# A change to a kernel

A Trainium2 kernel in Tile. Each change is traced through the code before it is run; then its result is given, and at the end why.

## The inputs

From the reference program:

~~~python
D_MODEL = 1024
BATCH = 1
SEQ = 1024
DEPTH = 1
GRID_W = 64
NA_HEAD_DIM = 64
NA_WIDTH = D_MODEL // 2
NA_HEADS = NA_WIDTH // NA_HEAD_DIM
NA_WIN_H = 8
NA_WIN_W = 16
GLA_HEADS = 4
GLA_KEY_WIDTH = D_MODEL // 4
GLA_VAL_WIDTH = D_MODEL // 2
GLA_DK = GLA_KEY_WIDTH // GLA_HEADS
GLA_DV = GLA_VAL_WIDTH // GLA_HEADS
GLA_GATE_RANK = 16
GLA_GATE_TAU = 16.0
GLA_CHUNK = 64
D_FF = 2816
ALPHA = (2 * DEPTH) ** 0.25
BETA = (8 * DEPTH) ** -0.25
LN_EPS = 1e-5
RMS_EPS = 1e-6
IN_SIZES = (NA_WIDTH, NA_WIDTH, NA_WIDTH,
            GLA_KEY_WIDTH, GLA_KEY_WIDTH,
            GLA_VAL_WIDTH, GLA_VAL_WIDTH,
            GLA_GATE_RANK, GLA_GATE_RANK,
            D_MODEL, D_MODEL)
N_IN = 3 * NA_WIDTH + 2 * GLA_KEY_WIDTH + 2 * GLA_VAL_WIDTH + 2 * GLA_GATE_RANK + 2 * D_MODEL
kernel_name = "hybrid_na_gla_macaron_deepnorm"
_drawn_inputs = setup_inputs
def setup_inputs(seed: int = 0) -> dict:
    key = jax.random.key(seed)
    ks = jax.random.split(key, 24)
    L, D, F = DEPTH, D_MODEL, D_FF
    nrm = lambda k, shape, scale: jax.random.normal(k, shape, jnp.float32) * scale
    col_scale = jnp.concatenate([jnp.full((sz,), BETA if i in (2, 5) else 1.0, jnp.float32)
                                 for i, sz in enumerate(IN_SIZES)])
    return {
        "x": nrm(ks[0], (BATCH, SEQ, D), 1.0),
        "ffn1_w_gate": nrm(ks[1], (L, D, F), D ** -0.5),
        "ffn1_w_up": nrm(ks[2], (L, D, F), D ** -0.5),
        "ffn1_w_down": nrm(ks[3], (L, F, D), BETA * F ** -0.5),
        "ln1_g": 1.0 + nrm(ks[4], (L, D), 0.02),
        "ln1_b": nrm(ks[5], (L, D), 0.02),
        "w_in": nrm(ks[6], (L, D, N_IN), D ** -0.5) * col_scale,
        "na_rpb": nrm(ks[7], (L, NA_HEADS, 2 * NA_WIN_H - 1, 2 * NA_WIN_W - 1), 0.02),
        "gla_w_dec2": nrm(ks[8], (L, 2, GLA_GATE_RANK, GLA_KEY_WIDTH), GLA_GATE_RANK ** -0.5),
        "gla_b_dec": nrm(ks[9], (L, 2, GLA_KEY_WIDTH), 0.01),
        "gla_norm_g": 1.0 + nrm(ks[10], (L, GLA_DV), 0.02),
        "w_branch_na": nrm(ks[11], (L, NA_WIDTH, D), NA_WIDTH ** -0.5),
        "w_branch_gla": nrm(ks[12], (L, GLA_VAL_WIDTH, D), GLA_VAL_WIDTH ** -0.5),
        "w_out": nrm(ks[13], (L, D, D), BETA * D ** -0.5),
        "ln2_g": 1.0 + nrm(ks[14], (L, D), 0.02),
        "ln2_b": nrm(ks[15], (L, D), 0.02),
        "ffn2_w_gate": nrm(ks[16], (L, D, F), D ** -0.5),
        "ffn2_w_up": nrm(ks[17], (L, D, F), D ** -0.5),
        "ffn2_w_down": nrm(ks[18], (L, F, D), BETA * F ** -0.5),
        "ln3_g": 1.0 + nrm(ks[19], (L, D), 0.02),
        "ln3_b": nrm(ks[20], (L, D), 0.02),
    }
def setup_inputs(seed=0):
    import zlib
    import numpy as np
    out = dict(_drawn_inputs(seed))
    spreads = {}
    factors = {'ln1_g': 2.734,
     'na_rpb': 200.0,
     'gla_w_dec2': 3.431,
     'gla_b_dec': 50.86,
     'gla_norm_g': 21.801,
     'ln2_g': 2.842,
     'ln2_b': 2.844,
     'ln3_g': 22.753,
     'ln3_b': 23.683,
     'ln1_b': 3.271}
    for name, (base, spread) in spreads.items():
        noise = np.random.default_rng([zlib.crc32(name.encode()), seed]).standard_normal(out[name].shape)
        drawn = base * np.exp(spread * noise) if base else spread * noise
        out[name] = __import__('jax').numpy.asarray(drawn.astype(out[name].dtype))
    for name, factor in factors.items():
        out[name] = (out[name] * factor).astype(out[name].dtype)
    return out
~~~

## The kernel

This version passes the check below. Parts that the changes do not touch are left out, as marked.

~~~python
from contextlib import ExitStack
import numpy as np
import concourse.bass as bass
import concourse.tile as tile
from concourse import mybir
from concourse._compat import with_exitstack
F32 = mybir.dt.float32
F32R = mybir.dt.float32r
U32 = mybir.dt.uint32
AF = mybir.ActivationFunctionType
ALU = mybir.AluOpType
AX = mybir.AxisListType
PSUM = bass.MemoryType.PSUM
DRAM = bass.MemoryType.DRAM
P = 128
D = 1024
S = 1024
KD = D // P
HF = 512
FT = 22
BLOCKS = ((0, 6), (6, 6), (12, 6), (18, 4))
ALPHA = float(np.float32(2.0 ** 0.25))
# ... lines 23 to 29 stand in the diff
BOFF = (0, 288, 288, 672)
NBIAS = 960
@with_exitstack
def hybrid_layer(ctx, tc, xT, wg1, wu1, wd1, wg2, wu2, wd2, wcol, wnv, wgv, wdl, wgate,
                 wbr, wout, lnp, bias, dec2, bdec, ng, ident_d, masks_d, outT):
    nc = tc.nc
    def pool(stack, name, bufs=1, space=None):
        kw = dict(name=name, bufs=bufs)
        if space is not None:
            kw["space"] = space
        if space is not DRAM:
            kw["reuse_waits"] = "tile"
        return stack.enter_context(tc.tile_pool(**kw))
    cpool = pool(ctx, "cpool")
# ... lines 44 to 49 stand in the diff
    dram = pool(ctx, "dram", 1, DRAM)
    uid = [0]
    def nm(s):
        uid[0] += 1
        return f"{s}_{uid[0]}"
    def const(shape, dt, src, name):
        t = cpool.tile(shape, dt, tag=name, name=name)
        nc.sync.dma_start(t, src)
        return t
    def load_w(src, n, resident=False):
        raw = wpool.tile([P, n], F32, tag="raw", name=nm("raw"), bufs=2)
        if resident:
            wh, wl = xpool.tile([P, n], F32R, tag="x", name=nm("wh")), \
                xpool.tile([P, n], F32R, tag="x", name=nm("wl"))
        else:
            wh = wpool.tile([P, n], F32R, tag="wh", name=nm("wh"))
            wl = wpool.tile([P, n], F32R, tag="wl", name=nm("wl"))
        with tc.high_priority(offset=HOIST):
            nc.sync.dma_start(raw, src)
            nc.scalar.activation(wh, raw, AF.Copy)
            nc.vector.tensor_tensor(wl, raw, wh.bitcast(F32), ALU.subtract)
        return wh, wl
    def mm_steps(ps, w, rhs):
        wh, wl = w
        m = ps.shape[0]
        n = len(rhs)
        for k in range(n):
            xh, xl = rhs[k]
            a = wh[:, k * m:(k + 1) * m]
# ... lines 79 to 88 stand in the diff
        nc.scalar.activation(hi, src, AF.Copy)
        nc.vector.tensor_tensor(lo, src, hi.bitcast(F32), ALU.subtract)
    def xtile(s):
        return xpool.tile([P, HF], F32R, tag="x", name=nm(s))
    def atile(dt=F32):
        return apool.tile([P, HF], dt, tag="a", name=nm("a"))
    x = [[None, None] for _ in range(KD)]
    first = load_w(wg1[0], D)
    for h in range(2):
        for k in range(KD):
            raw = atile()
            nc.sync.dma_start(raw, xT[k, :, h * HF:(h + 1) * HF])
            hi, lo = xtile("xh"), xtile("xl")
            split(raw, hi, lo)
            x[k][h] = (hi, lo)
    ident = const([P, P], F32, ident_d, "ident")
    lnt = const([P, 48], F32, lnp, "lnp")
    ones = cpool.tile([P, P], F32, tag="ones", name="ones")
# ... lines 107 to 185 stand in the diff
            nc.scalar.activation(hi, y, AF.Copy)
# ... lines 187 to 283 stand in the diff
            h, c = t // 4, (t % 4) * P
            ps = dps()
            for k in range(KD):
                xh, xl = x1[k][h]
                wh, wl = wq[k // 2]
                o = (k % 2) * HF
                a, b = xh[:, c:c + P], xl[:, c:c + P]
# ... lines 291 to 297 stand in the diff
    def spill(src, m, dst, scale=1.0):
        w = load_w(src, KD * m)
        for h in range(2):
            ps = dps((m, HF))
            yield from mm_steps(ps, w, x1h[h])
# ... lines 303 to 319 stand in the diff
    o_na = [[None, None] for _ in range(4)]
    blk = lambda t: t.rearrange("p (r b c) -> p b r c", r=8, b=4)
    unblk = lambda t: t.rearrange("p (b r c) -> p r b c", r=8, b=4)
    grid = lambda t: t.rearrange("p (r c) -> p r c", c=64)
    pair = {}
    def qk_pair(p):
        wq = load_w(wcol[p], D)
        wk = load_w(wcol[4 + p], D)
        k2 = [npool.tile([P, S], F32R, tag="k2", name=nm("k2"), bufs=4) for _ in range(2)]
        kl = npool.tile([P, S], F32R, tag="kl", name=nm("kl"), bufs=2)
        vp = npool.tile([P, 16, P], F32, tag="vp", name=nm("vp"), bufs=2)
# ... lines 331 to 337 left out
        for h in range(2):
            hs = slice(h * HF, (h + 1) * HF)
            pq = dps()
            yield from mm_steps(pq, wq, [(blk(hi), blk(lo)) for hi, lo in x1h[h]])
            sides = []
            for hh in range(2):
                a, o = slice(64 * hh, 64 * hh + 64), slice(64 - 64 * hh, 128 - 64 * hh)
                t = npool.tile([P, HF], F32R, tag="q2", name=nm("q2"), bufs=4)
                q2[hh][h] = t
                sides.append((hh, a, o))
                nc.scalar.activation(t[a], pq[a], AF.Copy, scale=0.125)
                nc.vector.scalar_tensor_tensor(t[o], pq[a], 0.125, t[a].bitcast(F32),
                                               ALU.mult, ALU.subtract)
            pk = dps()
            yield from mm_steps(pk, wk, x1h[h])
            for hh, a, o in sides:
                nc.scalar.activation(k2[hh][a, hs], pk[a], AF.Copy)
                nc.vector.tensor_copy(k2[hh][o, hs], pk[a])
                nc.vector.tensor_tensor(kl[a, hs], pk[a], k2[hh][a, hs].bitcast(F32),
                                        ALU.subtract)
    na_e, na_t, na_b, na_o = {}, {}, {}, {}
    def na_idx(i):
        return i // 16, (i // 8) % 2, (i // 4) % 2, i % 4
    def na_scores(i):
# ... lines 362 to 368 stand in the diff
        a = slice(64 * hh, 64 * hh + 64)
        w, c0 = COLW[b], COL0[b]
        nk = 12 * w
        ka = (slice(4 * rb, 4 * rb + 12), slice(c0, c0 + w))
        qa = slice(P * b, P * b + P)
        s = aux.tile([P, 384], F32, tag="s", name=nm("s"), bufs=2)
        nc.tensor.matmul(s[:, :nk], q2[hh][rb][:, qa], grid(k2[hh])[:, ka[0], ka[1]],
                         start=True, stop=False)
        nc.tensor.matmul(s[:, :nk], q2[hh][rb][a, qa], grid(kl)[a, ka[0], ka[1]],
                         start=False, stop=True)
        e = npool.tile([P, 384], F32, tag="e", name=nm("e"), bufs=3)
        sm = npool.tile([P, 4], F32, tag="sm", name=nm("sm"), bufs=4)
        nc.vector.tensor_tensor_reduce(e[:, :nk], s[:, :nk], bt[:, BOFF[b]:BOFF[b] + nk], -1.0,
                                       3.0e38, ALU.add, ALU.min, sm[:, 0:1])
        nc.scalar.activation(e[:, :nk], e[:, :nk], AF.Exp, bias=sm[:, 0:1], scale=-1.0,
                             accum_out=sm[:, 1:2])
        nc.vector.reciprocal(sm[:, 2:3], sm[:, 1:2])
        nc.vector.tensor_scalar(e[:, :nk], e[:, :nk], sm[:, 2:3], None, ALU.mult)
        na_e[i] = e
    def na_transpose(i):
        w = COLW[i % 4]
        e = na_e.pop(i)
        pt = aux.tile([P, 384], F32, tag="pt", name=nm("pt"), bufs=1)
        for g in range(3):
            nc.tensor.transpose(pt[:4 * w, g * P:(g + 1) * P], e[:, 4 * w * g:4 * w * (g + 1)],
                                ident)
        et = npool.tile([P, 384], F32, tag="et", name=nm("et"), bufs=2)
        nc.scalar.activation(et[:4 * w], pt[:4 * w], AF.Copy)
        na_t[i] = et
    def na_values(i):
        p, rb, hh, b = na_idx(i)
        vp = pair[p][3]
        if i % 8 == 0:
            na_o[i // 8] = aux.tile([P, HF], F32, tag="o", name=nm("po"), bufs=1)
        po = na_o[i // 8]
        et = na_t.pop(i)
        w = COLW[b]
        for g in range(3):
            nc.tensor.matmul(po[64 * hh:64 * hh + 64, b * P:(b + 1) * P],
                             vp[:4 * w, 4 * b + rb + g, 64 * hh:64 * hh + 64],
                             et[:4 * w, g * P:(g + 1) * P], start=g == 0, stop=g == 2)
        if i % 8 == 7:
# ... lines 411 to 436 stand in the diff
    dec2t = gp.tile([32, 4, P], F32, tag="dec2", name="dec2t")
    nc.sync.dma_start(dec2t, dec2)
    bdect = gp.tile([P, 4], F32, tag="bdec", name="bdect")
    nc.sync.dma_start(bdect, bdec)
    ngt = gp.tile([P, 1], F32, tag="ng", name="ngt")
    nc.sync.dma_start(ngt, ng)
    masks = gp.tile([P, 2, P], U32, tag="masks", name="masks")
    nc.sync.dma_start(masks, masks_d)
    rmask = gp.tile([P, S], F32, tag="rmask", name="rmask")
    nc.gpsimd.memset(rmask, 1.0)
    nc.gpsimd.memset(rmask.rearrange("p (n c) -> p n c", c=64)[:, :, 0:1], 0.0)
    az = [gp.tile([P, HF], F32, tag=f"az{i}", name=f"az{i}") for i in range(2)]
    for t in az:
        nc.gpsimd.memset(t, 0.0)
    dlT = gp.tile([32, S], F32, tag="dlT", name="dlT")
    nc.sync.dma_start(dlT, dls)
    ch = lambda t: t.rearrange("p (n c) -> p n c", c=64)
    heads = [dict() for _ in range(4)]
    def t4(tag):
        return gp.tile([P, S], F32, tag=tag, name=nm(tag))
    def gla_decay(hd):
        H = heads[hd]
        q2, k2 = t4("gq"), t4("gk")
        r = slice(64 * (hd % 2), 64 * (hd % 2) + 64)
        for half in (slice(0, 64), slice(64, 128)):
            nc.sync.dma_start(q2[half], gqk[hd // 2, r])
            nc.sync.dma_start(k2[half], gqk[2 + hd // 2, r])
        v = gp.tile([P, 8, P], F32, tag="gvt", name=nm("gvt"))
        nc.sync.dma_start(v, gv[:, :, hd * P:(hd + 1) * P].rearrange("t p e -> p t e"))
        z, nl = t4("gz"), t4("gn")
        for h in range(2):
            hs = slice(h * HF, (h + 1) * HF)
            ps = aux.tile([P, HF], F32, tag="s", name=nm("zs"), bufs=2)
            nc.tensor.matmul(ps, dec2t[:, hd], dlT[:, hs], start=True, stop=True)
            nc.scalar.activation(z[:, hs], ps, AF.Identity, bias=bdect[:, hd:hd + 1])
        nc.vector.scalar_tensor_tensor(nl, z, -1.0, z, ALU.mult, ALU.min)
        nc.scalar.activation(nl, nl, AF.Exp)
        nc.scalar.activation(nl, nl, AF.Ln, bias=1.0)
        nc.vector.scalar_tensor_tensor(z, z, 0.0, nl, ALU.min, ALU.subtract)
        nc.vector.tensor_tensor_scan(nl[0:64], rmask[0:64], z[0:64], 0.0, ALU.mult, ALU.add)
        nc.vector.tensor_tensor_scan(nl[64:128, ::-1], rmask[64:128], z[64:128, ::-1], 0.0,
                                     ALU.mult, ALU.add)
# ... lines 479 to 485 left out
        nc.scalar.activation(z, z, AF.Exp, scale=1.0 / 16)
        nc.vector.tensor_tensor(z, z, k2, ALU.mult)
        nc.scalar.activation(dec, bl, AF.Exp, scale=1.0 / 16)
        nc.scalar.activation(kt, nl, AF.Exp, scale=-1.0 / 16)
        nc.vector.tensor_tensor(kt, kt, k2, ALU.mult)
        nc.scalar.activation(qt, nl, AF.Exp, scale=1.0 / 16)
        nc.vector.tensor_tensor(qt, qt, q2, ALU.mult)
        ket = gp.tile([P, 8, P], F32, tag="ket", name=nm("ket"))
        st = gp.tile([P, 16, P], F32, tag="st", name=nm("st"))
# ... lines 495 to 497 left out
    def gla_ktrans(hd, h):
        H = heads[hd]
        ps = aux.tile([P, HF], F32, tag="pt", name=nm("kps"), bufs=1)
# ... lines 501 to 505 left out
    def gla_state(hd, j, c):
        H = heads[hd]
        st, dec, a = H["st"], H["dec"], slice(64 * c, 64 * c + 64)
        ps = aux.tile([P, 4, P], F32, tag="s", name=nm("sadd"), bufs=2)
# ... lines 510 to 525 left out
    def gla_attn(hd, h, i):
        H = heads[hd]
        a = slice(64 * i, 64 * i + 64)
        ps = aux.tile([P, HF], F32, tag="s", name=nm("att"), bufs=2)
# ... lines 530 to 536 left out
    def gla_out(hd, h):
        H = heads[hd]
        po = aux.tile([P, HF], F32, tag="o", name=nm("go"), bufs=1)
        for t in range(4):
            nc.tensor.matmul(po[:, t * P:(t + 1) * P], az[h][:, t * P:(t + 1) * P],
                             H["v"][:, 4 * h + t], start=True, stop=False)
            for c in range(2):
                n = 8 * h + 2 * t + c
                nc.tensor.matmul(po[64 * c:64 * c + 64, t * P:(t + 1) * P],
                                 H["qt"][:, 64 * n:64 * n + 64], H["st"][:, n], start=False,
                                 stop=True)
        sq = gp.tile([P, HF], F32, tag="sq", name=nm("sq"))
        nc.scalar.activation(sq, po, AF.Square)
        ss = gp.tile([P, 4, 4], F32, tag="ss", name=nm("ss"), bufs=2)
        va, t0, r0, rr = (ss[:, i] for i in range(4))
        nc.vector.tensor_reduce(va, sq.rearrange("p (t e) -> p t e", e=P), axis=AX.X, op=ALU.add)
        nc.vector.tensor_scalar(va, va, 1.0 / P, RMS_EPS, ALU.mult, ALU.add)
        nc.scalar.activation(t0, va, AF.Ln)
        nc.scalar.activation(r0, t0, AF.Exp, scale=-0.5)
        nc.vector.tensor_tensor(t0, r0, r0, ALU.mult)
        nc.vector.tensor_tensor(t0, t0, va, ALU.mult)
        nc.vector.tensor_scalar(t0, t0, -0.5, 1.5, ALU.mult, ALU.add)
        nc.vector.tensor_tensor(rr, r0, t0, ALU.mult)
        on = gp.tile([P, 4, P], F32, tag="on", name=nm("on"))
        nc.vector.tensor_tensor(on, po.rearrange("p (t e) -> p t e", e=P),
                                rr.unsqueeze(2).to_broadcast([P, 4, P]), ALU.mult)
        H["on"] = on
    def gla_otrans(hd, h):
        on = heads[hd]["on"]
        pt = aux.tile([P, HF], F32, tag="pt", name=nm("opt"), bufs=1)
        for t in range(4):
            nc.tensor.transpose(pt[:, t * P:(t + 1) * P], on[:, t], ident)
        sb = gp.tile([P, HF], F32, tag="gst", name=nm("gst"))
        nc.scalar.activation(sb, pt, AF.Copy, scale=ngt[:, 0:1])
        nc.sync.dma_start(gos[hd, :, h * HF:(h + 1) * HF], sb)
    def gate_na(j):
        wga = load_w(wgate[j], D)
        wb = load_w(wbr[0, j], HF)
# ... lines 575 to 581 stand in the diff
            nc.vector.tensor_tensor(sb, sb, py, ALU.mult)
            nc.sync.dma_start(m1s[j, :, h * HF:(h + 1) * HF], sb)
    og = [[None, None] for _ in range(4)]
    def out_gate(i):
        w = load_w(wcol[12 + i], D)
# ... lines 587 to 593 stand in the diff
            nc.vector.tensor_tensor(sb, sb, og_in, ALU.mult)
# ... lines 595 to 668 stand in the diff
def _moving(w):
    return np.ascontiguousarray(w.reshape(4, 2, P, HF).transpose(0, 2, 1, 3)).reshape(4, P, 2 * HF)
def _bias(rpb):
    rows, gw = 16, 64
    out = np.full((8, 2, P, NBIAS), NEG, np.float32)
    q = np.arange(P)
    for rb in range(2):
# ... lines 676 to 691 left out
def _layout(a):
    f = lambda n: np.asarray(a[n], dtype=np.float32)
    w_in = f("w_in")[0]
    ins = {"xT": np.ascontiguousarray(f("x")[0].T).reshape(KD, P, S)}
    for i in (1, 2):
        ins[f"wg{i}"] = _cols(f(f"ffn{i}_w_gate")[0])
        ins[f"wu{i}"] = _cols(f(f"ffn{i}_w_up")[0])
        ins[f"wd{i}"] = _cols(f(f"ffn{i}_w_down")[0], FT)
    cols = np.concatenate([w_in[:, 0:1024], w_in[:, 1536:2048], w_in[:, 2560:3072]], axis=1)
    ins["wcol"] = _cols(cols)
    ins["wnv"] = _moving(w_in[:, 1024:1536])
    ins["wgv"] = _moving(w_in[:, 2048:2560])
    ins["wdl"] = np.ascontiguousarray(
        w_in[:, 3072:3104].reshape(KD, P, 32).transpose(1, 0, 2)).reshape(P, 256)
    ins["wgate"] = _cols(w_in[:, 3104:5152])
    ins["wbr"] = np.stack([_cols(f("w_branch_na")[0], 4), _cols(f("w_branch_gla")[0], 4)])
    ins["wout"] = _cols(f("w_out")[0])
# ... lines 709 to 711 left out
    w2 = f("gla_w_dec2")[0]
# ... lines 713 to 722 left out
    same = (s // 64) == (c // 64)
# ... lines 724 to 740 left out
~~~

## The check

Each version is built for the chip and then run in the instruction-level simulator with its race detector on. The run must end, and the outputs must be finite and agree with the reference within bounds. A version can fail by a data race, a semaphore race, a deadlock, NaN or inf, wrong values, a read of memory that it has not written, or a refusal by the build. The simulator fills memory that was never written with NaN and refuses most reads of bytes that still belong to an earlier tile. Tile gives a tile its slot at its first write; tiles of one tag take their slots in the order in which the code first writes them, while other ready work may be reordered; a deadlock over slots is found when the kernel is built.

## Change 1, to the kernel above

~~~diff
--- before.py
+++ after.py
@@ -23,7 +23,13 @@
 LN_EPS = 1e-5
 RMS_EPS = 1e-6
 NEG = -1.0e30
-HOIST = 400
+HOIST = 100
+GLA_T0 = 15.0
+GLA_DT = 36.0
+NA_T0 = 2.0
+STEP = 0.65
+LAGS_A = (4.0, 7.0, 8.0)
+LAGS_B = (2.6, 4.0, 5.0)
 LN_POOL = (1, 2, 3, 5)
 COL0 = (0, 8, 24, 40)
 COLW = (24, 32, 32, 24)
@@ -44,6 +50,7 @@
     xpool = pool(ctx, "xpool", 32)
     apool = pool(ctx, "apool", 16)
     wpool = pool(ctx, "wpool", 4)
+    lp = pool(ctx, "lp")
     dense = pool(ctx, "dense", 4, PSUM)
     aux = pool(ctx, "aux", 1, PSUM)
     PE = mybir.EngineType.PE
@@ -79,10 +86,7 @@
             nc.tensor.matmul(ps, a, xh, start=k == 0, stop=False)
             nc.tensor.matmul(ps, a, xl, start=False, stop=False)
             nc.tensor.matmul(ps, wl[:, k * m:(k + 1) * m], xh, start=False, stop=k == n - 1)
-            yield
-    def mm_col(ps, w, rhs):
-        for _ in mm_steps(ps, w, rhs):
-            pass
+            yield STEP * ps.shape[-1] / HF
     def dps(shape=(P, HF)):
         return dense.tile(list(shape), F32, tag="d", name=nm("d"))
     def split(src, hi, lo):
@@ -107,79 +111,133 @@
     nc.gpsimd.memset(ones, 1.0)
     ones_r = cpool.tile([P, P], F32R, tag="ones_r", name="ones_r")
     nc.scalar.activation(ones_r, ones, AF.Copy)
-    def layer_norm_steps(z, n, idx, eps, spool, tpool, nt, sink):
-        g0 = idx * 16
-        nt4 = n // P
-        def sums(dt=F32):
-            return spool.tile([P, HF], dt, tag="sl", name=nm("sl"), bufs=2)[:, :n]
-        def tmp(dt=F32):
-            return tpool.tile([P, HF], dt, tag="hr", name=nm("hr"), bufs=nt)[:, :n]
-        def pst(tag, bufs=1):
-            return aux.tile([P, HF], F32, tag=tag, name=nm("pl"), bufs=bufs)[:, :n]
-        s = sums()
-        nc.vector.tensor_tensor(s, z[0], z[1], ALU.add)
-        for d in (2, 3):
-            nc.vector.tensor_tensor(s, s, z[d], ALU.add)
-        sr = tmp(F32R)
-        nc.scalar.activation(sr, s, AF.Copy)
-        pc = pst("o")
-        nc.tensor.matmul(pc, ones_r, sr, start=True, stop=True)
-        nc.vector.scalar_tensor_tensor(s, pc, -4.0 / 512, s, ALU.mult, ALU.add)
-        q = sums()
-        for d in range(KD):
-            nc.vector.scalar_tensor_tensor(z[d], pc, -1.0 / 512, z[d], ALU.mult, ALU.add)
+    pending = []
+    clock = [0.0]
+    def at(delay, fn):
+        uid[0] += 1
+        pending.append((clock[0] + delay, uid[0], fn))
+        pending.sort(key=lambda e: e[:2])
+    def run(*streams):
+        for st_ in streams:
+            for cost in st_:
+                clock[0] += cost
+                while pending and pending[0][0] <= clock[0]:
+                    pending.pop(0)[2]()
+    def flush():
+        while pending:
+            clock[0] = max(clock[0], pending[0][0])
+            pending.pop(0)[2]()
+    def hoist():
+        return tc.high_priority(offset=HOIST)
+    class Norm:
+        def __init__(self, n, idx, eps, sums, tmp, sink, lags, gap=0.0):
+            self.z, self.n, self.g0, self.eps = [], n, idx * 16, eps
+            self.sums, self.tmp_, self.sink, self.lags, self.gap = sums, tmp, sink, lags, gap
+            self.pc = None
+            self.done = 0
+        def tmp(self, dt=F32):
+            return self.tmp_(dt)[:, :self.n]
+        def pst(self, tag, bufs=1):
+            return aux.tile([P, HF], F32, tag=tag, name=nm("pl"), bufs=bufs)[:, :self.n]
+        def add(self, z):
+            self.z.append(z)
+            d = len(self.z) - 1
             if d == 0:
-                nc.scalar.activation(q, z[d], AF.Square)
+                self.s = self.sums()[:, :self.n]
+                self.q = self.sums()[:, :self.n]
+            elif d == 1:
+                nc.vector.tensor_tensor(self.s, self.z[0], z, ALU.add)
+            elif d < 4:
+                nc.vector.tensor_tensor(self.s, self.s, z, ALU.add)
+                if d == 3:
+                    self.sr = self.tmp(F32R)
+                    nc.scalar.activation(self.sr, self.s, AF.Copy)
+                    at(self.lags[0], self.shift)
+            if self.pc is not None:
+                self.centre()
+        def shift(self):
+            self.pc = self.pst("o")
+            nc.tensor.matmul(self.pc, ones_r, self.sr, start=True, stop=True)
+            nc.vector.scalar_tensor_tensor(self.s, self.pc, -4.0 / 512, self.s, ALU.mult, ALU.add)
+            self.centre()
+        def centre(self):
+            while self.done < len(self.z):
+                d, z = self.done, self.z[self.done]
+                nc.vector.scalar_tensor_tensor(z, self.pc, -1.0 / 512, z, ALU.mult, ALU.add)
+                if d == 0:
+                    nc.scalar.activation(self.q, z, AF.Square)
+                else:
+                    sq = self.tmp()
+                    nc.scalar.activation(sq, z, AF.Square)
+                    (nc.gpsimd if d in LN_POOL else nc.vector).tensor_tensor(
+                        self.q, self.q, sq, ALU.add)
+                if d > 3:
+                    nc.vector.tensor_tensor(self.s, self.s, z, ALU.add)
+                self.done += 1
+            if self.done == KD:
+                at(self.lags[1], self.stats)
+        def stats(self):
+            nt4 = self.n // P
+            sm = lp.tile([P, 8, 4], F32, tag="ln_sm", name=nm("ln_sm"), bufs=1)
+            dl, ve, sd, r0, t1, r, ex, dl2 = (sm[:, i, :nt4] for i in range(8))
+            for src, dst in ((self.s, dl), (self.q, ex)):
+                st = self.pst("pt")
+                for t in range(nt4):
+                    nc.tensor.transpose(st[:, t * P:(t + 1) * P], src[:, t * P:(t + 1) * P],
+                                        ident)
+                nc.vector.tensor_reduce(dst, st.rearrange("p (t e) -> p t e", e=P), axis=AX.X,
+                                        op=ALU.add)
+                if dst is dl:
+                    nc.vector.tensor_scalar(dl2, dl, 2.0 / D, None, ALU.mult)
+                    nc.vector.tensor_scalar(dl, dl, 1.0 / D, None, ALU.mult)
+                    nc.vector.tensor_tensor(t1, dl, dl, ALU.mult)
+                    nc.vector.tensor_scalar(t1, t1, -1.0, self.eps, ALU.mult, ALU.add)
+            nc.vector.scalar_tensor_tensor(ve, ex, 1.0 / D, t1, ALU.mult, ALU.add)
+            nc.scalar.activation(sd, ve, AF.Sqrt)
+            nc.vector.reciprocal(r0, sd)
+            nc.vector.tensor_tensor(r0, r0, ve, ALU.mult)
+            nc.vector.tensor_tensor(sd, sd, r0, ALU.add)
+            nc.vector.reciprocal(r, sd)
+            self.dg = []
+            for eng, v in ((nc.vector, None), (nc.gpsimd, dl2)):
+                dg = self.tmp()
+                for t in range(nt4):
+                    eng.tensor_scalar(dg[:, t * P:(t + 1) * P], ident, r[:, t:t + 1],
+                                      2.0 if v is None else v[:, t:t + 1], ALU.mult, ALU.mult)
+                self.dg.append(dg)
+                if v is None and self.tmp_.single:
+                    self.spread(0)
+            at(self.lags[2], self.scale)
+        def spread(self, i):
+            n = self.n
+            if n == HF:
+                ps = self.pst("s", 2)
+            elif i == 0:
+                self.both = aux.tile([P, HF], F32, tag="s", name=nm("pl"), bufs=2)
+                ps = self.both[:, :n]
             else:
-                sq = tmp()
-                nc.scalar.activation(sq, z[d], AF.Square)
-                (nc.gpsimd if d in LN_POOL else nc.vector).tensor_tensor(q, q, sq, ALU.add)
-            if d > 3:
-                nc.vector.tensor_tensor(s, s, z[d], ALU.add)
-        sm = tpool.tile([P, 8, 4], F32, tag="ln_sm", name=nm("ln_sm"), bufs=1)
-        dl, ve, sd, r0, t1, r, ex, dl2 = (sm[:, i, :nt4] for i in range(8))
-        for src, dst in ((s, dl), (q, ex)):
-            st = pst("pt")
-            for t in range(nt4):
-                nc.tensor.transpose(st[:, t * P:(t + 1) * P], src[:, t * P:(t + 1) * P], ident)
-            nc.vector.tensor_reduce(dst, st.rearrange("p (t e) -> p t e", e=P), axis=AX.X,
-                                    op=ALU.add)
-            if dst is dl:
-                nc.vector.tensor_scalar(dl2, dl, 2.0 / D, None, ALU.mult)
-                nc.vector.tensor_scalar(dl, dl, 1.0 / D, None, ALU.mult)
-                nc.vector.tensor_tensor(t1, dl, dl, ALU.mult)
-                nc.vector.tensor_scalar(t1, t1, -1.0, eps, ALU.mult, ALU.add)
-        nc.vector.scalar_tensor_tensor(ve, ex, 1.0 / D, t1, ALU.mult, ALU.add)
-        nc.scalar.activation(sd, ve, AF.Sqrt)
-        nc.vector.reciprocal(r0, sd)
-        nc.vector.tensor_tensor(r0, r0, ve, ALU.mult)
-        nc.vector.tensor_tensor(sd, sd, r0, ALU.add)
-        nc.vector.reciprocal(r, sd)
-        pr = []
-        for eng, v in ((nc.vector, None), (nc.gpsimd, dl2)):
-            dg = tmp()
-            for t in range(nt4):
-                eng.tensor_scalar(dg[:, t * P:(t + 1) * P], ident, r[:, t:t + 1],
-                                  2.0 if v is None else v[:, t:t + 1], ALU.mult, ALU.mult)
-            if n == HF:
-                ps = pst("s", 2)
-            elif v is None:
-                both = aux.tile([P, HF], F32, tag="s", name=nm("pl"), bufs=2)
-                ps = both[:, :n]
+                ps = self.both[:, n:2 * n]
+            nc.tensor.matmul(ps, ones, self.dg[i], start=True, stop=True)
+            if i == 0:
+                self.pr = [ps]
             else:
-                ps = both[:, n:2 * n]
-            nc.tensor.matmul(ps, ones, dg, start=True, stop=True)
-            pr.append(ps)
-        yield
-        for d in range(KD):
-            nc.vector.tensor_tensor(z[d], z[d], pr[0], ALU.mult)
-            nc.vector.tensor_tensor(z[d], z[d], pr[1], ALU.subtract)
-            nc.scalar.activation(z[d], z[d], AF.Identity, scale=lnt[:, g0 + d:g0 + d + 1],
-                                 bias=lnt[:, g0 + 8 + d:g0 + 9 + d])
-            sink(d, z[d])
-    def finish(steps):
-        for _ in steps:
-            pass
+                self.pr.append(ps)
+        def scale(self):
+            if not self.tmp_.single:
+                self.spread(0)
+            self.spread(1)
+            for d in range(KD):
+                if self.gap:
+                    at(d * self.gap, lambda d=d: self.apply(d))
+                else:
+                    self.apply(d)
+        def apply(self, d):
+            z, g = self.z[d], self.g0 + d
+            nc.vector.tensor_tensor(z, z, self.pr[0], ALU.mult)
+            nc.vector.tensor_tensor(z, z, self.pr[1], ALU.subtract)
+            nc.scalar.activation(z, z, AF.Identity, scale=lnt[:, g:g + 1],
+                                 bias=lnt[:, g + 8:g + 9])
+            self.sink(d, z)
     def to_x(xn, h):
         def sink(d, y):
             hi, lo = xtile("xh"), xtile("xl")
@@ -187,97 +245,100 @@
             nc.gpsimd.tensor_tensor(lo, y, hi.bitcast(F32), ALU.subtract)
             xn[d][h] = (hi, lo)
         return sink
-    def ffn(x, wg, wu, wd, idx, first, parts, sink_of):
-        with ExitStack() as st:
-            hp = pool(st, "hp", 14)
-            tp = pool(st, "tp")
-            acc = [[None, None] for _ in range(KD)]
-            ht = [[None, None] for _ in range(FT)]
-            def glu(f, ws, h):
-                rhs = [x[k][h] for k in range(KD)]
-                pg = dps()
-                mm_col(pg, ws[0], rhs)
-                pu = dps()
-                mm_col(pu, ws[1], rhs)
-                sl = tp.tile([P, HF], F32, tag="sl", name=nm("sl"), bufs=2)
+    def tagged(pl, tags, bufs):
+        c = [0]
+        def alloc(dt=F32):
+            c[0] += 1
+            t = tags[c[0] % len(tags)]
+            return pl.tile([P, HF], dt, tag=t, name=nm(t), bufs=bufs)
+        alloc.single = bufs * len(tags) == 1
+        return alloc
+    def stage():
+        return lp.tile([P, HF], F32, tag="sl", name=nm("sl"), bufs=2)
+    def ffn(stack, x, wg, wu, wd, idx, first, parts, sink_of):
+        hp = pool(stack, "hp", 14)
+        acc = [[None, None] for _ in range(KD)]
+        ht = [[None, None] for _ in range(FT)]
+        sums, tmp = tagged(hp, ("hh", "hl"), 14), tagged(hp, ("hr",), 2)
+        def glu(f, ws, h):
+            rhs = [x[k][h] for k in range(KD)]
+            pg = dps()
+            yield from mm_steps(pg, ws[0], rhs)
+            pu = dps()
+            yield from mm_steps(pu, ws[1], rhs)
+            with hoist():
+                sl = stage()
                 nc.scalar.activation(sl, pg, AF.Silu)
-                hr = tp.tile([P, HF], F32, tag="hr", name=nm("hr"), bufs=2)
+                hr = tmp()
                 nc.vector.tensor_tensor(hr, pu, sl, ALU.mult)
-                hi = hp.tile([P, HF], F32R, tag="hh", name=nm("hh"))
-                lo = hp.tile([P, HF], F32R, tag="hl", name=nm("hl"))
-                split(hr, hi, lo)
-                ht[f][h] = (hi, lo)
-            def down(b, d, w, h, c0=0, cn=HF):
-                f0, n = BLOCKS[b]
-                ps = dps()[:, :cn]
-                mm_col(ps, w, [(a[:, c0:c0 + cn], b[:, c0:c0 + cn])
-                               for a, b in (ht[f][h] for f in range(f0, f0 + n))])
+            hi = hp.tile([P, HF], F32R, tag="hh", name=nm("hh"))
+            lo = hp.tile([P, HF], F32R, tag="hl", name=nm("hl"))
+            split(hr, hi, lo)
+            ht[f][h] = (hi, lo)
+        def down(b, d, w, h, c0=0, cn=HF):
+            f0, n = BLOCKS[b]
+            ps = dps()[:, :cn]
+            yield from mm_steps(ps, w, [(a[:, c0:c0 + cn], b[:, c0:c0 + cn])
+                                        for a, b in (ht[f][h] for f in range(f0, f0 + n))])
+            with hoist():
                 if b == 0:
-                    a = atile()
+                    a = acc[d][h] = atile()
                     nc.vector.scalar_tensor_tensor(a, x[d][h][0].bitcast(F32), 2 * ALPHA, ps,
                                                    ALU.mult, ALU.add)
                     nc.vector.scalar_tensor_tensor(a, x[d][h][1].bitcast(F32), 2 * ALPHA, a,
                                                    ALU.mult, ALU.add)
-                    acc[d][h] = a
                 else:
                     a = acc[d][h][:, c0:c0 + cn]
-                    with tc.high_priority(offset=HOIST):
-                        nc.vector.tensor_tensor(a, a, ps, ALU.add)
-            def down_block(b):
-                f0, n = BLOCKS[b]
-                for d in range(KD):
-                    w = load_w(wd[d, :, f0 * P:(f0 + n) * P], n * P)
-                    for h in range(2):
-                        down(b, d, w, h)
-            def gate_up(f):
-                return load_w(wg[f], D), load_w(wu[f], D)
-            w2 = []
-            for f in (0, 1):
-                ws = (first, load_w(wu[f], D)) if f == 0 and first else gate_up(f)
-                glu(f, ws, 0)
-                w2.append(ws)
-            for f in (0, 1):
-                glu(f, w2[f], 1)
-            last = len(BLOCKS) - 1
-            for b, (f0, n) in enumerate(BLOCKS):
-                for f in range(2 if b == 0 else f0, f0 + 1 if b == last else f0 + n):
-                    ws = gate_up(f)
-                    for h in range(2):
-                        glu(f, ws, h)
-                    if f == f0:
-                        down_block(b - 1)
-            f0, n = BLOCKS[last]
-            for f in range(f0 + 1, f0 + n):
-                glu(f, gate_up(f), 0)
-            glu(f0 + 1, gate_up(f0 + 1), 1)
-            wr = [load_w(wd[d, :, f0 * P:(f0 + n) * P], n * P, True) for d in range(KD)]
-            pend = []
-            for h, c0, cn in parts:
-                for d in range(KD):
-                    down(last, d, wr[d], h, c0, cn)
-                ln = layer_norm_steps([acc[d][h][:, c0:c0 + cn] for d in range(KD)], cn, idx,
-                                      4 * LN_EPS, tp, tp, 2, sink_of(h, c0, cn))
-                next(ln)
-                pend.append(ln)
-                if h == 0:
-                    for f in range(f0 + 2, f0 + n):
-                        glu(f, gate_up(f), 1)
-                    finish(pend.pop())
-            for ln in pend:
-                finish(ln)
+                    nc.vector.tensor_tensor(a, a, ps, ALU.add)
+        def down_block(b):
+            f0, n = BLOCKS[b]
+            for d in range(KD):
+                w = load_w(wd[d, :, f0 * P:(f0 + n) * P], n * P)
+                for h in range(2):
+                    run(down(b, d, w, h))
+        def gate_up(f):
+            return load_w(wg[f], D), load_w(wu[f], D)
+        w2 = []
+        for f in (0, 1):
+            ws = (first, load_w(wu[f], D)) if f == 0 and first else gate_up(f)
+            run(glu(f, ws, 0))
+            w2.append(ws)
+        for f in (0, 1):
+            run(glu(f, w2[f], 1))
+        last = len(BLOCKS) - 1
+        for b, (f0, n) in enumerate(BLOCKS):
+            for f in range(2 if b == 0 else f0, f0 + 1 if b == last else f0 + n):
+                ws = gate_up(f)
+                for h in range(2):
+                    run(glu(f, ws, h))
+                if f == f0:
+                    down_block(b - 1)
+        f0, n = BLOCKS[last]
+        for f in range(f0 + 1, f0 + n):
+            run(glu(f, gate_up(f), 0))
+        run(glu(f0 + 1, gate_up(f0 + 1), 1))
+        wr = [load_w(wd[d, :, f0 * P:(f0 + n) * P], n * P, True) for d in range(KD)]
+        for h, c0, cn in parts:
+            ln = Norm(cn, idx, 4 * LN_EPS, sums, tmp, sink_of(h, c0, cn),
+                      LAGS_A if h == 0 else LAGS_B, 2.0 if h == 0 else 0.0)
+            for d in range(KD):
+                run(down(last, d, wr[d], h, c0, cn))
+                ln.add(acc[d][h][:, c0:c0 + cn])
+            if h == 0:
+                for f in range(f0 + 2, f0 + n):
+                    run(glu(f, gate_up(f), 1))
+    region = tc.manual_schedule(engines={PE})
+    region.__enter__()
     x1 = [[None, None] for _ in range(KD)]
-    ffn(x, wg1, wu1, wd1, 0, first, ((0, 0, HF), (1, 0, HF)), lambda h, c0, cn: to_x(x1, h))
+    ffn1 = ExitStack()
+    ffn(ffn1, x, wg1, wu1, wd1, 0, first, ((0, 0, HF), (1, 0, HF)),
+        lambda h, c0, cn: to_x(x1, h))
     vscr = dram.tile([S, HF], F32, tag="vscr", name="vscr")
     gqk = dram.tile([4, P, S], F32, tag="gqk", name="gqk")
     gv = dram.tile([8, P, HF], F32, tag="gv", name="gv")
     gos = dram.tile([4, P, S], F32, tag="gos", name="gos")
     m1s = dram.tile([KD, P, S], F32, tag="m1s", name="m1s")
     dls = dram.tile([32, S], F32, tag="dls", name="dls")
-    x1h = [[x1[k][h] for k in range(KD)] for h in range(2)]
-    mix = ExitStack()
-    sp = pool(mix, "stage", 2)
-    def stage():
-        return sp.tile([P, HF], F32, tag="sl", name=nm("stage"))
     def tok_major(w_d, dst):
         wq = [load_w(w_d[i], 1024) for i in range(4)]
         for t in range(8):
@@ -291,7 +352,7 @@
                 nc.tensor.matmul(ps, a, wh[:, o:o + HF], start=k == 0, stop=False)
                 nc.tensor.matmul(ps, a, wl[:, o:o + HF], start=False, stop=False)
                 nc.tensor.matmul(ps, b, wh[:, o:o + HF], start=False, stop=k == KD - 1)
-                yield
+                yield STEP
             sb = stage()
             nc.scalar.activation(sb, ps, AF.Copy)
             nc.sync.dma_start(dst(t), sb)
@@ -303,17 +364,10 @@
             sb = stage()
             nc.scalar.activation(sb[:m], ps, AF.Copy, scale=scale)
             nc.sync.dma_start(dst[:, h * HF:(h + 1) * HF], sb[:m])
-    def weave(streams, events):
-        events = sorted(events, key=lambda e: e[0])
-        n = 0
-        i = 0
-        for st_ in streams:
-            for _ in st_:
-                n += 1
-                while i < len(events) and events[i][0] <= n:
-                    events[i][1]()
-                    i += 1
-        assert i == len(events), (i, len(events), n)
+    run(tok_major(wnv, lambda t: vscr[t * P:(t + 1) * P, :]))
+    assert not pending
+    ffn1.close()
+    x1h = [[x1[k][h] for k in range(KD)] for h in range(2)]
     vgrid = vscr.rearrange("(r c) e -> r c e", c=64)
     nap = ExitStack()
     npool = pool(nap, "npool")
@@ -362,7 +416,7 @@
         p, rb, hh, b = na_idx(i)
         q2, k2, kl, vp = pair[p]
         if b == 0:
-            bt = npool.tile([P, NBIAS], F32, tag="bt", name=nm("bt"), bufs=2)
+            bt = npool.tile([P, NBIAS], F32, tag="bt", name=nm("bt"), bufs=1)
             nc.sync.dma_start(bt, bias[2 * p + hh, rb])
             na_b[i // 4] = bt
         bt = na_b[i // 4]
@@ -411,26 +465,27 @@
             hi, lo = atile(F32R), atile(F32R)
             split(po, hi, lo)
             o_na[p][rb] = (unblk(hi), unblk(lo))
-    def na_events(s0, s1, n):
-        ev = []
+    def na_events(s0, s1, t0, t1):
+        u = (t1 - t0) / (s1 - s0)
         for s in range(s0, s1):
-            t = (s - s0) * n / (s1 - s0)
-            u = n / (s1 - s0) / 3
+            t = t0 + (s - s0) * u
             if s >= 3:
-                ev.append((t, lambda i=s - 3: na_values(i)))
+                at(t, lambda i=s - 3: na_values(i))
             if 2 <= s < 66:
-                ev.append((t + u, lambda i=s - 2: na_transpose(i)))
+                at(t + u / 3, lambda i=s - 2: na_transpose(i))
             if s < 64:
-                ev.append((t + 2 * u, lambda i=s: na_scores(i)))
-        return ev
-    region = tc.manual_schedule(engines={PE})
-    region.__enter__()
-    weave([tok_major(wnv, lambda t: vscr[t * P:(t + 1) * P, :]), qk_pair(0)], [])
+                at(t + 2 * u / 3, lambda i=s: na_scores(i))
+    run(qk_pair(0))
     gl = [spill(wcol[8 + i], P, gqk[i], 0.125 if i < 2 else 1.0) for i in range(4)]
-    weave([gl[0], spill(wdl, 32, dls), qk_pair(1)], na_events(0, 16, 62))
-    weave([gl[1], gl[2], qk_pair(2)], na_events(16, 32, 62))
-    weave([gl[3], qk_pair(3)], na_events(32, 48, 46))
-    weave([tok_major(wgv, lambda t: gv[t])], na_events(48, 67, 62))
+    na_events(0, 16, NA_T0, 41)
+    run(gl[0], spill(wdl, 32, dls), qk_pair(1))
+    na_events(16, 32, NA_T0, 41)
+    run(gl[1], gl[2], qk_pair(2))
+    na_events(32, 48, NA_T0, 31)
+    run(gl[3], qk_pair(3))
+    na_events(48, 67, NA_T0, 41)
+    run(tok_major(wgv, lambda t: gv[t]))
+    flush()
     nap.close()
     gla = ExitStack()
     gp = pool(gla, "gp")
@@ -575,7 +630,7 @@
         for h in range(2):
             pg = dps()
             yield from mm_steps(pg, wga, x1h[h])
-            sb = gp.tile([P, HF], F32, tag="m1", name=nm("m1"))
+            sb = lp.tile([P, HF], F32, tag="hr", name=nm("m1"), bufs=1)
             nc.scalar.activation(sb, pg, AF.Sigmoid)
             py = dps()
             yield from mm_steps(py, wb, [o_na[k][h] for k in range(4)])
@@ -587,7 +642,7 @@
         for h in range(2):
             ps = dps()
             yield from mm_steps(ps, w, x1h[h])
-            og_in = sp.tile([P, HF], F32, tag="hr", name=nm("ld"), bufs=1)
+            og_in = wpool.tile([P, HF], F32, tag="raw", name=nm("ld"), bufs=2)
             nc.sync.dma_start(og_in, gos[i, :, h * HF:(h + 1) * HF])
             sb = stage()
             nc.scalar.activation(sb, ps, AF.Silu)
@@ -595,74 +650,76 @@
             hi, lo = atile(F32R), atile(F32R)
             split(sb, hi, lo)
             og[i][h] = (hi, lo)
-    ev = [(0, lambda: gla_decay(0))]
+    gla_decay(0)
     for hd in range(4):
-        b = 22 + 46 * hd
-        add = lambda t, f, *a: ev.append((t, lambda: f(*a)))
-        add(b, gla_ktrans, hd, 0)
-        add(b + 1, gla_ktrans, hd, 1)
+        b = GLA_T0 + GLA_DT * hd
+        add = lambda t, f, *a: at(b + t, lambda: f(*a))
+        add(0, gla_ktrans, hd, 0)
+        add(1, gla_ktrans, hd, 1)
+        for i in range(4):
+            add(2 + 1.3 * i, gla_attn, hd, i // 2, i % 2)
         for i, (j, c) in enumerate(((0, 0), (0, 1), (1, 0), (1, 1))):
-            add(b + 3 + 2 * i, gla_state, hd, j, c)
-        for i in range(4):
-            add(b + 12 + 2 * i, gla_attn, hd, i // 2, i % 2)
-        add(b + 24, gla_out, hd, 0)
-        add(b + 34, gla_otrans, hd, 0)
-        add(b + 34.5, gla_out, hd, 1)
-        add(b + 44, gla_otrans, hd, 1)
+            add(8 + 1.3 * i, gla_state, hd, j, c)
+        add(20, gla_out, hd, 0)
+        add(27, gla_otrans, hd, 0)
+        add(27.2, gla_out, hd, 1)
+        add(33, gla_otrans, hd, 1)
         if hd < 3:
-            add(b + 21, gla_decay, hd + 1)
-    weave([gate_na(j) for j in range(KD)] + [out_gate(i) for i in range(4)], ev)
-    region.__exit__(None, None, None)
+            add(21, gla_decay, hd + 1)
+    run(*[gate_na(j) for j in range(KD)], *[out_gate(i) for i in range(4)])
+    assert not pending
     gla.close()
     mrg = ExitStack()
     mp = pool(mrg, "mp", 16)
     ogh = [[og[k][h] for k in range(4)] for h in range(2)]
     mg = [[None, None] for _ in range(KD)]
-    for j in range(KD):
+    def merge(j):
         wga = load_w(wgate[KD + j], D)
         wb = load_w(wbr[1, j], HF)
         for h in range(2):
+            m1 = wpool.tile([P, HF], F32, tag="raw", name=nm("ld"), bufs=2)
+            nc.sync.dma_start(m1, m1s[j, :, h * HF:(h + 1) * HF])
             pg = dps()
-            mm_col(pg, wga, x1h[h])
-            py = dps()
-            mm_col(py, wb, ogh[h])
-            m1 = sp.tile([P, HF], F32, tag="hr", name=nm("ld"), bufs=1)
-            nc.sync.dma_start(m1, m1s[j, :, h * HF:(h + 1) * HF])
+            yield from mm_steps(pg, wga, x1h[h])
             sb = stage()
             nc.scalar.activation(sb, pg, AF.Sigmoid)
+            py = dps()
+            yield from mm_steps(py, wb, ogh[h])
             nc.vector.tensor_tensor(sb, sb, py, ALU.mult)
             nc.vector.tensor_tensor(sb, sb, m1, ALU.add)
-            hi = mp.tile([P, HF], F32R, tag="mh", name=nm("mh"), bufs=16)
-            lo = mp.tile([P, HF], F32R, tag="ml", name=nm("ml"), bufs=16)
+            hi = mp.tile([P, HF], F32R, tag="mh", name=nm("mh"))
+            lo = mp.tile([P, HF], F32R, tag="ml", name=nm("ml"))
             split(sb, hi, lo)
             mg[j][h] = (hi, lo)
+    def project(d, h, sink):
+        w = load_w(wout[d], D)
+        ps = dps()
+        yield from mm_steps(ps, w, [mg[k][h] for k in range(KD)])
+        a = atile()
+        with hoist():
+            nc.vector.scalar_tensor_tensor(a, x1[d][h][0].bitcast(F32), ALPHA, ps, ALU.mult,
+                                           ALU.add)
+        nc.vector.scalar_tensor_tensor(a, x1[d][h][1].bitcast(F32), ALPHA, a, ALU.mult, ALU.add)
+        sink.add(a)
+    for j in range(KD):
+        run(merge(j))
     x2 = [[None, None] for _ in range(KD)]
-    pend = None
+    sums, tmp = tagged(lp, ("sl",), 2), tagged(lp, ("hr",), 1)
     for h in range(2):
-        zs = []
+        ln = Norm(HF, 1, LN_EPS, sums, tmp, to_x(x2, h), LAGS_B if h else LAGS_A,
+                  0.0 if h else 2.0)
         for d in range(KD):
-            w = load_w(wout[d], D)
-            ps = dps()
-            mm_col(ps, w, [mg[k][h] for k in range(KD)])
-            a = atile()
-            with tc.high_priority(offset=HOIST):
-                nc.vector.scalar_tensor_tensor(a, x1[d][h][0].bitcast(F32), ALPHA, ps, ALU.mult,
-                                               ALU.add)
-            nc.vector.scalar_tensor_tensor(a, x1[d][h][1].bitcast(F32), ALPHA, a, ALU.mult,
-                                           ALU.add)
-            zs.append(a)
-            if d == 3 and pend is not None:
-                finish(pend)
-        pend = layer_norm_steps(zs, HF, 1, LN_EPS, sp, sp, 1, to_x(x2, h))
-        next(pend)
-    finish(pend)
+            run(project(d, h, ln))
     mrg.close()
-    mix.close()
     def to_out(h, c0, cn):
         def sink(d, y):
             nc.sync.dma_start(outT[d, :, h * HF + c0:h * HF + c0 + cn], y)
         return sink
-    ffn(x2, wg2, wu2, wd2, 2, None, ((0, 0, HF), (1, 0, HF // 2), (1, HF // 2, HF // 2)), to_out)
+    with ExitStack() as ffn2:
+        ffn(ffn2, x2, wg2, wu2, wd2, 2, None,
+            ((0, 0, HF), (1, 0, HF // 2), (1, HF // 2, HF // 2)), to_out)
+        flush()
+    region.__exit__(None, None, None)
 def _cols(w, k=8):
     n = w.shape[1] // P
     return np.ascontiguousarray(w.reshape(k, P, n, P).transpose(2, 1, 0, 3)).reshape(n, P, k * P)
~~~

### Trace

1. The hunks.
 - Constants: `HOIST` becomes 100, and lag tables are added.
 - `lp`: a new SBUF pool, bufs 1.
 - `mm_steps`: yields a cost, 0.65 per 512-column step. `mm_col` goes.
 - `at/run/flush`: an event clock that decides when callbacks are emitted.
 - `Norm`: replaces `layer_norm_steps`. PSUM tags o, pt, s; tiles from `sums` and `tmp`.
 - `ffn`: `sums` from tags hh/hl (14 each), `tmp` from tag hr (2). `manual_schedule(engines={PE})` now spans the whole kernel from ffn1 on.
 - `tok_major(wnv)`: runs before `ffn1.close()`.
 - Attention: `bt` bufs 1, events placed by time.
 - GLA: new times, attn emitted before state.
 - `m1` moves to lp tag hr; loads move to wpool tag raw.
 - Merge and project: generators with `Norm(HF, 1, ...)`, `tmp` of lp hr, bufs 1.
 - ffn2: parts (0,0,512), (1,0,256), (1,256,256), then `flush()`.

2. Emission order. `run` adds each yielded cost and then fires events whose time has come. With PE in a manual region, the emission order of its matmuls is read as its execution order. The weaving of NA and GLA matmuls between dense ones, before and after the change, exists for that.

3. ffn1, h=0. A last-block down is 4 steps, 2.6. `add` of d=3 writes `sr` (tag hr), and the shift follows 4.0 later, during d=5. `centre` then squares z[0..] through hr tiles that are released at once. With T the time of d=7: stats T+7, scale about T+15, and apply every 2.0 to about T+29.
 - Can the glu stall? Stats takes both hr slots for dg0 and dg1 until the spreads at T+15. glu(20,h1) ends at T+10.4, and its `hr` waits for dg0's slot, so pu20 stays in its dense slot. PE goes on with pg of glu(21) into one of the three other dense slots, and reaches the spreads during that product. No cycle forms.
 - h=1 starts at T+20.8, and its `sr` comes at T+31.2, well past the spreads.

4. ffn1, h=1, into `tok_major`. E is the end of the downs: stats E+4, scale E+9, gap 0, so `x1[k][1]` is filled at about E+9. `tok_major` first reads h=1 at t=4, E+20.8. x1[k][0] was filled by T+29, before E=T+41.6. `x1h` is built after `tok_major` ends, with `assert not pending` satisfied.

5. hh/hl in the last block: (18,0), (18,1), (19..21,0), (19,1) make 6, then 2 more, plus at most s and q of successive norms, against 14 slots. This fits.

6. NA. The run `gl[0]`, wdl, `qk_pair(1)` costs 10.4+10.4+20.8=41.6, and its events lie between 2 and 41. `bt` with one slot is refetched once its four score reductions are done; those reductions do not depend on the later fetch. `flush()` drains before `nap.close()`.

7. GLA. Total cost is 8·15.6+4·10.4=166.4; the last event is at 15+108+33=156, so the assert holds. `out_gate(3)` starts at 156.0, and its first `gos[3]` load is emitted after its 8 steps, 161.2, later than `gla_otrans(3,1)`. `gla_attn` bodies are left out; az of head hd is last read at b+27.2 and rewritten at b+38.

8. Merge and raw. The order in tag raw is wga, wb, m1(h0), m1(h1), with 2 slots. m1(h0) waits only for wga's conversion. The next wga waits for m1(h0)'s add, which needs only weights already converted. No cycle.

9. Project norm, `tmp` with one slot. dg0 is written and `if v is None and self.tmp_.single: self.spread(0)` emits its matmul before dg1 takes the slot. dg1 is freed at scale: d=7 at T, stats T+7, scale about T+15; the next half's `sr` comes at d=3, T+20.8. In order. Its s is first written at T+10.4, after the stats transposes. Closed by those numbers.

10. ffn2, the two half-width parts. `STEP * ps.shape[-1] / HF` with 256 columns gives 0.325; a down is 1.3 and a part 10.4. Set 0 at the start of part (1,0,256), norm N1, using LAGS_B (2.6, 4, 5).
 - N1: d=3 added at 5.2, shift at about 7.8, d=7 added at 10.4, which closes `centre` and calls `at(4.0, stats)`, due 14.4.
 - Norm N2 of part (1,256,256) begins at 10.4. The first step at or past 14.4 is 10.4+13·0.325=14.625, so N1.stats fires there. It writes dg0 and dg1, each by `dg = self.tmp()`, and schedules scale at 19.625.
 - N2 adds d=3 at 15.6: `self.sr = self.tmp(F32R)`, shift due at 18.2.
 - The step at 18.2 fires N2.shift; the first step past 19.625 is about 19.825, firing N1.scale.

11. Does N2's `sr` have a slot? Here `tmp` is `tagged(hp, ("hr",), 2)`, so `single` is False and stats emits no spread. The last hr tiles first written before `sr` are dg0 and dg1, which fill both slots. They are read only by `nc.tensor.matmul(ps, ones, self.dg[i], ...)` in N1.scale. So the activation writing `sr` waits for spread(0).
 - On PE, the emitted order is N2.shift's `matmul(self.pc, ones_r, self.sr)` first, then spread(0). The shift waits for `sr`, `sr` for dg0's slot, and dg0's slot for spread(0), which stands behind the shift.
 - Could rounding swap them? They lie about 1.6 apart, five steps. Could `sr` be first written before dg0? Tiles of one tag are first written in code order, and stats runs at 14.625, before 15.6.
 - Could another hr slot be free? Both bufs are counted, and the narrower views still come from full [P, HF] tiles. The cycle stands.

12. Forecast: every earlier region orders its events soundly, but in ffn2 the second half-width norm's `sr` cannot get a slot in tag hr until a matmul placed behind its own consumer on PE. The cycle does not depend on timing, provided the manual region pins PE order. It should be found as a slot deadlock when the kernel is built, before any value is computed.

Verdict before the run: it deadlocks (chance of passing: 8 in 100).

### Result

The version deadlocked.

~~~text
DeadlockException: Deadlock detected!
Tile hr_2733_15463 (needed by I-15464, InstActivation from kernel.py::154) is waiting for a slot of tag 'hr' of pool 'hp' (bufs=2); all of that tag's slots are held by hr_2730_15446, hr_2731_15449.
If the tiles on a line above must be live at the same time, raise bufs= for their tag or give some of them another tag.
  line 793, in kernel: with tile.TileContext(nc) as tc:
~~~

## Trying a fix

Step 11 found this: hr_2730 and hr_2731 are the first half-width norm's dg0 and dg1, and hr_2733 is the second norm's sr, refused by bufs=2 of hp's tag hr. A third slot suffices, and leaves the lags and PE order alone.

~~~diff
--- before.py
+++ after.py
@@ -260,5 +260,5 @@
         acc = [[None, None] for _ in range(KD)]
         ht = [[None, None] for _ in range(FT)]
-        sums, tmp = tagged(hp, ("hh", "hl"), 14), tagged(hp, ("hr",), 2)
+        sums, tmp = tagged(hp, ("hh", "hl"), 14), tagged(hp, ("hr",), 3)
         def glu(f, ws, h):
             rhs = [x[k][h] for k in range(KD)]
~~~

With dg0 and dg1 held, sr takes the third slot. Its shift frees that slot, and the squares pass through it one at a time until N1.scale, none waiting for a later matmul. The second norm's stats come after both spreads. Space grows by 2 KiB, to 62 KiB in hp, below the 64 KiB that mp takes beside the same lasting pools. The remaining risk is a fault in the left-out GLA bodies or a race hidden so far. Chance of passing: 85 in 100.

The patched version passed the check.

The pass confirms that a third hr slot is enough in the simulator, and the message lists dg0 and dg1 as holders; the patched version was not run on a chip. The patch cures the fault, keeps the lags and the TensorE order, and gives up 2 KiB per partition of SBUF. The same line also serves the norms of the first `ffn`, and the code shows no other place to mend.

## Why change 1 failed

The deciding rule is Tile's: a tile gets its slot at its first write, and tiles of one tag are first written in code order, so `sr` cannot go ahead of the dg tiles. That the TensorE region keeps emission order is inferred, as the message prints the slot side alone. Before the change each dg's matmul was emitted directly after it, before the `yield`, so no dg slot outlived that part of the norm.

On a chip. The build stops while the instructions are being ordered, so no program exists and nothing reaches a chip.

The trace in hindsight. The forecast was right, and steps 10 and 11 decided it. Recounting the costs of steps 3 to 10 (2.6 per full-width down, 10.4 per glu, 41.6, 166.4, 161.2, the hh/hl count of 8) gives the same numbers. One detail of step 3 is false: `z[0]` is squared into `self.q`, and only the later squares pass through hr tiles; nothing in the forecast rests on it. Step 7 noted that the `gla_attn` bodies are left out. Step 2 took emission order as TensorE order from the region's name; the result supports that without printing it. The result also settles the doubt of step 11 about another free slot. The patched version passed with the orders of steps 3 and 9 in it, though neither was run in isolation.

To carry over. When a helper is split into delayed callbacks under a fixed engine order, list per tag the tiles alive between callbacks of two successive instances, and check that no tile of the second needs a slot freed only by an instruction that the fixed order puts behind that tile's own consumer. Do it at the narrowest width, where the delays overlap most.
